# A change to a kernel

A Trainium2 kernel in Tile. Each change is traced through the code before it is run; then its result is given, and at the end why.

## The inputs

From the reference program:

~~~python
D_MODEL = 1024
BATCH = 1
SEQ = 512
DEPTH = 1
MLA_HEADS = 8
MLA_Q_RANK = 384
MLA_KV_RANK = 256
MLA_NOPE_DIM = 64
MLA_ROPE_DIM = 32
MLA_V_DIM = 64
MLA_QK_DIM = MLA_NOPE_DIM + MLA_ROPE_DIM
FOX_HEADS = 8
FOX_HEAD_DIM = 64
FOX_WIDTH = FOX_HEADS * FOX_HEAD_DIM
MIX_WIDTH = MLA_HEADS * MLA_V_DIM + FOX_WIDTH
ROPE_THETA = 10000.0
BLOCK_Q = 128
IN_SPLITS = (MLA_Q_RANK, MLA_KV_RANK, MLA_ROPE_DIM, FOX_WIDTH, FOX_WIDTH, FOX_WIDTH, FOX_HEADS)
IN_WIDTH = sum(IN_SPLITS)
PEER_HEADS = 8
N_KEYS = 128
N_EXPERTS = N_KEYS * N_KEYS
PEER_QDIM = 256
PEER_HALF = PEER_QDIM // 2
PEER_TOPK = 16
PEER_CHUNK = 64
EPS = 1e-6
kernel_name = "hybrid_mla_fox_peer_adaln_layer"
_drawn_inputs = setup_inputs
def setup_inputs(seed: int = 0) -> dict:
    key = jax.random.key(seed)
    ks = jax.random.split(key, 24)
    f32 = jnp.float32
    D = D_MODEL
    def nrm(k, shape, scale):
        return jax.random.normal(k, shape, f32) * scale
    def gain(k, n):
        return 1.0 + 0.02 * jax.random.normal(k, (n,), f32)
    x = jax.random.normal(ks[0], (BATCH, SEQ, D), f32)
    c = jax.random.normal(ks[1], (BATCH, D), f32)
    offset = jax.random.randint(ks[2], (BATCH, 1), 0, 1024, dtype=jnp.int32)
    positions = (offset + jnp.arange(SEQ, dtype=jnp.int32)[None, :]).astype(jnp.int32)
    return {
        "x": x,
        "c": c,
        "positions": positions,
        "w_ada": nrm(ks[3], (D, 6 * D), 0.5 * D ** -0.5),
        "b_ada": nrm(ks[4], (6 * D,), 0.01),
        "norm1_g": gain(ks[5], D),
        "w_in": nrm(ks[6], (D, IN_WIDTH), D ** -0.5),
        "mla_qa_g": gain(ks[7], MLA_Q_RANK),
        "mla_kva_g": gain(ks[8], MLA_KV_RANK),
        "w_uq": nrm(ks[9], (MLA_Q_RANK, MLA_HEADS * MLA_QK_DIM), MLA_Q_RANK ** -0.5),
        "w_ukv": nrm(ks[10], (MLA_KV_RANK, MLA_HEADS * (MLA_NOPE_DIM + MLA_V_DIM)), MLA_KV_RANK ** -0.5),
        "mla_q_g": gain(ks[11], MLA_QK_DIM),
        "mla_k_g": gain(ks[12], MLA_QK_DIM),
        "fox_q_g": gain(ks[13], FOX_HEAD_DIM),
        "fox_k_g": gain(ks[14], FOX_HEAD_DIM),
        "b_f": 2.0 + 0.5 * jax.random.normal(ks[15], (FOX_HEADS,), f32),
        "w_o": nrm(ks[16], (MIX_WIDTH, D), MIX_WIDTH ** -0.5),
        "norm2_g": gain(ks[17], D),
        "w_pq": nrm(ks[18], (D, PEER_HEADS * PEER_QDIM), D ** -0.5),
        "sub_keys": nrm(ks[19], (PEER_HEADS, 2, N_KEYS, PEER_HALF), PEER_HALF ** -0.5),
        "peer_u": nrm(ks[20], (N_EXPERTS, D), D ** -0.5),
        "peer_v": nrm(ks[21], (N_EXPERTS, D), PEER_HEADS ** -0.5),
    }
def setup_inputs(seed=0):
    import zlib
    import numpy as np
    out = dict(_drawn_inputs(seed))
    spreads = {}
    factors = {'b_ada': 5.929,
     'norm1_g': 8.0,
     'mla_qa_g': 8.0,
     'mla_kva_g': 8.0,
     'mla_q_g': 8.0,
     'mla_k_g': 8.0,
     'fox_q_g': 8.0,
     'fox_k_g': 8.0,
     'b_f': 4.512,
     'norm2_g': 6.703}
    for name, (base, spread) in spreads.items():
        noise = np.random.default_rng([zlib.crc32(name.encode()), seed]).standard_normal(out[name].shape)
        drawn = base * np.exp(spread * noise) if base else spread * noise
        out[name] = __import__('jax').numpy.asarray(drawn.astype(out[name].dtype))
    for name, factor in factors.items():
        out[name] = (out[name] * factor).astype(out[name].dtype)
    return out
~~~

## The kernel

This version passes the check below. Parts that the changes do not touch are left out, as marked.

~~~python
import math
from contextlib import ExitStack
import numpy as np
import concourse.bass as bass
import concourse.bacc as bacc
import concourse.tile as tile
from concourse import mybir
from concourse.bass_utils import run_bass_kernel_spmd
F32 = mybir.dt.float32
F32R = mybir.dt.float32r
F16 = mybir.dt.float16
I32 = mybir.dt.int32
U16 = mybir.dt.uint16
AF = mybir.ActivationFunctionType
OP = mybir.AluOpType
AX = mybir.AxisListType
PSUM = bass.MemoryType.PSUM
P = 128
S = 512
D = 1024
KD = D // P
NT = S // P
H = 8
QR, KVR, ND, RD, VD = 384, 256, 64, 32, 64
QK = ND + RD
FD = 64
EPS = 1e-6
NK = 128
TOPK = 16
NE = NK * NK
PAIRS = [(a, b) for a in range(TOPK) for b in range(TOPK) if (a + 1) * (b + 1) <= TOPK]
NP = len(PAIRS)
BIG = 1e30
# ... lines 34 to 44 stand in the diff
        nb = TOPK // (a + 1)
        a2 = a
        while a2 < TOPK and TOPK // (a2 + 1) == nb:
            a2 += 1
        runs.append((col, a, a2 - a, nb))
        col += (a2 - a) * nb
        a = a2
    return runs
def pipe(tasks, lag=1):
    live, tasks, n = [], iter(tasks), 0
    while True:
        t = next(tasks, None)
        if t is not None:
            live.append((n, t))
        elif not live:
            return
        for s, g in reversed(live):
            if (n - s) % lag == 0 and next(g, live) is live:
                live = [x for x in live if x[1] is not g]
        n += 1
        yield
class Layer:
    def __init__(self, ctx, tc, I, out):
# ... lines 68 to 74 stand in the diff
        self.wk = pool("wk", 2)
        self.ps = pool("ps", 8, space=PSUM)
        self.dr = pool("dr", 1, space=bass.MemoryType.DRAM)
    def bank(self, shape=(P, 512), name="bank"):
        return self.ps.tile(list(shape), F32, name=name, tag="bank")
    def k4(self, shape, name, dt=F32):
        return self.k4p.tile(list(shape), dt, name=name, tag="k4")
    def k3(self, shape, name, dt=F32):
# ... lines 83 to 102 stand in the diff
            pb = self.bank()
            for j in range(n):
                self.nc.tensor.transpose(pb[:rows, j * P:(j + 1) * P], srcs[j0 + j], self.ident)
            evac(j0, n, pb[:rows, :n * P].rearrange("p (n t) -> p n t", n=n))
    def ecopy(self, dst, src, i=0):
        if i % 2:
            self.nc.vector.tensor_copy(dst, src)
        else:
            self.nc.scalar.copy(dst, src)
    def into(self, dst, i=0):
        return lambda j, n, p: self.ecopy(dst[:, j:j + n, :], p, i + j // 4)
    def scaled(self, dst, a, b=None):
        def f(j, n, p):
            for q in range(n):
                d, s, x = dst[:, j + q, :], p[:, q, :], j + q
                if x % 2:
                    if b is None:
                        self.nc.vector.tensor_scalar(d, s, a[:, x:x + 1], None, op0=OP.mult)
                    else:
                        self.nc.vector.tensor_scalar(d, s, a[:, x:x + 1], b[:, x:x + 1], op0=OP.mult, op1=OP.add)
                else:
                    self.nc.scalar.activation(d, s, AF.Identity, scale=a[:, x:x + 1],
                                              bias=0.0 if b is None else b[:, x:x + 1])
        return f
    def mm(self, pb, lhs, rhs, kd):
        for k in range(kd):
            self.nc.tensor.matmul(pb, lhs(k), rhs(k), start=(k == 0), stop=(k == kd - 1))
    def setup(self):
        nc, cp, I = self.nc, self.cp, self.I
        v = nc.vector
        self.csb = cp.tile([P, KD], F32, name="csb")
        nc.sync.dma_start(self.csb, I["c"])
        self.cols = cp.tile([P, 6 * KD], F32, name="cols")
        nc.sync.dma_start(self.cols, I["cols"])
# ... lines 137 to 142 stand in the diff
        v.tensor_scalar(self.ident, jp, 0.0, None, op0=OP.is_equal)
        self.tri = cp.tile([P, P], F32, name="tri")
        v.tensor_scalar(self.tri, jp, 0.0, None, op0=OP.is_ge)
        self.ones = cp.tile([P, P], F32, name="ones")
        v.memset(self.ones, 1.0)
        self.mask = cp.tile([P, S], F32, name="mask")
# ... lines 149 to 171 left out
    def rope_tables(self):
        nc, cp, I = self.nc, self.cp, self.I
# ... lines 174 to 192 left out
        for _ in range(3):
# ... lines 194 to 201 left out
        for src, dst in ((r, sn), (rc, cs)):
# ... lines 203 to 206 left out
        for j, name in enumerate("qk"):
            g1 = rg[:, j * RD:j * RD + hf][:, None, :].to_broadcast([P, NT, hf])
            g2 = rg[:, j * RD + hf:(j + 1) * RD][:, None, :].to_broadcast([P, NT, hf])
            c = cp.tile([P, NT, RD], F32, name="rc_" + name)
            s = cp.tile([P, NT, RD], F32, name="rs_" + name)
            v.tensor_tensor(out=c[:, :, :hf], in0=cs, in1=g1, op=OP.mult)
            v.tensor_tensor(out=c[:, :, hf:], in0=cs, in1=g2, op=OP.mult)
            v.scalar_tensor_tensor(out=s[:, :, :hf], in0=sn, scalar=-1.0, in1=g2, op0=OP.mult, op1=OP.mult)
            v.tensor_tensor(out=s[:, :, hf:], in0=sn, in1=g1, op=OP.mult)
            self.rope[name] = (c, s)
    def load(self, out, in_):
# ... lines 218 to 245 stand in the diff
                                               in1=self.cols[:, gain * KD:][:, cs], op0=OP.add, op1=OP.mult)
    def mod_row(self, j, name, row):
        nc = self.nc
        t = self.k4([P, D], name)
        self.mods[name] = t
# ... lines 251 to 258 stand in the diff
            nc.vector.tensor_tensor(out=t[:, c], in0=pb, in1=b, op=OP.add)
    def normed_T(self, dst, x, a, b):
        nc = self.nc
# ... lines 262 to 268 stand in the diff
    def weights(self, name, src=None):
        if name not in self.wt:
            self.wt[name] = self.wload(self.I[name] if src is None else src)
        return self.wt[name]
    def hidden(self, i, T):
        T["hT"] = self.k4([P, KD, P], "hT")
        x = self.k4([P, D], "x")
        if i < 2:
            self.nc.sync.dma_start(x, self.I["x"][i * P:(i + 1) * P, :])
        else:
            self.load(x, self.I["x"][i * P:(i + 1) * P, :])
        yield from self.normed_T(T["hT"], x, self.mods["a1"], self.mods["b1"])
    def latent_q(self, i, T):
# ... lines 282 to 293 stand in the diff
        nc, v = self.nc, self.nc.vector
# ... lines 295 to 306 stand in the diff
        T.update(kpe=kf[:, :RD], fl=kf[:, RD:], sspe=ss[:, 2:3])
        yield
        T["lT"] = self.k3([P, 5, P], "lT")
        self.transposes([cl[:, k * P:(k + 1) * P] for k in range(5)], self.scaled(T["lT"], self.latg))
        self.forget(i, T)
    def forget(self, i, T):
        nc = self.nc
        v = nc.vector
        z, e, s2, pl = (self.sm([P, H], x) for x in ("fz", "fe", "fs", "fp"))
# ... lines 316 to 318 left out
        v.tensor_scalar(s2, e, 2.0, None, op0=OP.add)
# ... lines 320 to 328 left out
        pb = self.bank()
# ... lines 330 to 332 left out
        T["fcum"] = self.sm([P, H], "fcum", bufs=NT)
        v.tensor_copy(T["fcum"], pb[:, :H])
    def mla_tile(self, i, T):
        wuq, wkv = self.weights("w_uq"), self.weights("w_ukv")
        nc = self.nc
        v, g = nc.vector, nc.gpsimd
        lT = T["lT"]
# ... lines 340 to 349 stand in the diff
        q3 = [p[:, :HQ * QK].rearrange("p (h d) -> p h d", h=HQ) for p in pq]
        ss, rs = self.sm([P, 2, H], "ssa"), self.sm([P, 2, H], "rsa")
        qa, ka = self.k3([P, H, QK], "qa"), self.k3([P, H, QK], "ka")
        for a in range(2):
            nc.scalar.activation(qa[:, a * HQ:(a + 1) * HQ], q3[a], AF.Square)
        nc.scalar.activation(ka[:, :, :ND], k3, AF.Square)
# ... lines 356 to 362 stand in the diff
        v.tensor_tensor(out=ka[:, :, :ND], in0=k3, in1=rs[:, 1][:, :, None].to_broadcast([P, H, ND]), op=OP.mult)
        hf = RD // 2
        bc = lambda t, n: t[:, None, :].to_broadcast([P, H, n])
        c, s = (t[:, i] for t in self.rope["q"])
        t1, t2 = self.sm([P, H, RD], "t1", bufs=1), self.sm([P, H, RD], "t2", bufs=1)
        x = qa[:, :, ND:]
# ... lines 369 to 374 left out
        k1, k2 = self.sm([P, RD], "k1"), self.sm([P, RD], "k2")
# ... lines 376 to 384 left out
    def head_transposes(self, dst, src, rows, gain):
        def ev(j, n, p):
            if gain is None:
                self.nc.vector.tensor_copy(dst[:, j:j + n, :], p)
            else:
                self.nc.scalar.activation(dst[:, j:j + n, :], p, AF.Identity, scale=gain)
        self.transposes([src[:, h, :] for h in range(H)], ev, rows)
    def fox_qk(self, i, T, j):
# ... lines 393 to 405 stand in the diff
        nc.gpsimd.tensor_copy(f[:, :, FD + 1 - j], T["fcum"])
        name = ("Kb", "Qb")[j]
        T[name] = self.k4([FD + 2, H, P], name)
        self.head_transposes(T[name], f, FD + 2, self.qcol_b if j else None)
# ... lines 410 to 416 stand in the diff
        nc, v = self.nc, self.nc.vector
        n = (i + 1) * P
        Q, K = (("Qa", "Ka"), ("Qb", "Kb"))[g]
        A = T[i].setdefault("att", {})
        if h == 0:
            A[g] = self.sm([P, H], "amn", bufs=4), self.sm([P, H], "asm", bufs=4)
        mn, sm = A[g]
        ps = self.bank()
# ... lines 425 to 456 left out
        self.transposes([o[:, k * P:(k + 1) * P] for k in range(4)], self.into(T[i]["oT"][:, 4 * g:4 * g + 4, :], g))
    def heads(self, i, T):
        return [self.head(i, T, g, h) for g in range(2) for h in range(H)]
    def out_proj(self, i, T, half):
        nc = self.nc
        if half == 0:
            self.x[i] = self.k4([P, D], "x1")
            self.load(self.x[i], self.I["x"][i * P:(i + 1) * P, :])
# ... lines 465 to 471 stand in the diff
        if half == 1:
            nc.sync.dma_start(self.xd[i], self.x[i])
        yield
    def queries(self, group, T, c):
        nc = self.nc
# ... lines 477 to 493 stand in the diff
        yield
        for a in range(len(group)):
            pb = self.bank()
# ... lines 497 to 517 stand in the diff
        if i == group[0]:
            T[i]["h2T"] = [self.k4([P, KD // 2, len(group) * P], "h2T") for _ in range(2)]
        hT, a = T[group[0]]["h2T"], group.index(i)
        yield from self.normed_T(full, self.x[i], self.mods["a2"], self.mods["b2"])
        for q in range(2):
            nc.gpsimd.tensor_copy(hT[q][:, :, a * P:(a + 1) * P], full[:, q * 4:(q + 1) * 4, :])
        if i == SPARSE:
            self.h2 = self.k4([P, KD, P], "h2")
# ... lines 526 to 528 left out
    def dense_h2(self):
        nc = self.nc
        self.hhi, self.hlo = ([self.k4([P, 2, ND_T], x, F32R) for _ in range(4)] for x in ("hhi", "hlo"))
        for i in DENSE:
# ... lines 533 to 535 left out
            for q in range(4):
                hi, lo, src = self.hhi[q][:, :, t:t + P], self.hlo[q][:, :, t:t + P], h[:, 2 * q:2 * q + 2]
                nc.scalar.copy(hi, src)
                nc.vector.tensor_tensor(out=lo, in0=src, in1=hi, op=OP.subtract)
    def top16(self, src, scratch, vals, idx):
        v = self.nc.vector
        v.max(out=vals[:, :8], in_=src)
        v.max_index(out=idx[:, :8], in_max=vals[:, :8], in_values=src)
# ... lines 544 to 587 stand in the diff
        e = self.k3([P, 3, P], "e")
        ei = self.sm([P, 2, P], "ei", I32, bufs=1)
        v.tensor_scalar(ei[:, 0], ids, 7, None, op0=OP.logical_shift_right)
        v.tensor_scalar(ei[:, 1], ids, NK - 1, None, op0=OP.bitwise_and)
        v.tensor_copy(e[:, :2], ei)
        nc.scalar.activation(e[:, 2], gate, AF.Copy, scale=GSCALE)
        eT = self.k3([P, 3, P], "eT")
        pb = self.bank()
        for q in range(3):
            nc.tensor.transpose(pb[:, q * P:(q + 1) * P], e[:, q], self.ident)
        v.tensor_copy(eT.rearrange("p a b -> p (a b)"), pb[:, :3 * P])
        t0 = DENSE.index(i) * P
        e16 = self.sm([P, 4, P], "e16", F16, bufs=1)
        v.tensor_copy(e16[:, :3], eT[:, :3])
# ... lines 602 to 608 stand in the diff
                v.tensor_tensor(out=o12[:, 0], in0=self.io16, in1=bc(0), op=OP.is_equal)
                v.tensor_tensor(out=o12[:, 1], in0=self.io16, in1=bc(1), op=OP.is_equal)
                v.tensor_tensor(out=hl[:, 0], in0=o12[:, 0], in1=bc(2), op=OP.mult)
                nc.gpsimd.tensor_tensor(out=hl[:, 1], in0=o12[:, 0], in1=bc(3), op=OP.mult)
                for t4 in range(0, OT, 4):
                    pb = self.bank()
                    for t in range(4):
                        for z in range(2):
                            nc.tensor.matmul(pb[:, t * P:(t + 1) * P], o12[:, 1, :, t4 + t], hl[:, z, :, t4 + t],
                                             start=(z == 0), stop=(z == 1))
                    nc.scalar.activation(st[:, :, q + t4:q + t4 + 4].rearrange("p i t -> p t i"),
# ... lines 620 to 626 stand in the diff
                                          in_offset=bass.IndirectOffsetOnAxis(ap=ids[:, k:k + 1], axis=0))
        return t
    def sparse_steps(self, ids, gate):
        nc = self.nc
        v = nc.vector
        n = H * TOPK
        a = self.cp.tile([P, n], F32, name="sact")
        w = self.cp.tile([P, n], F32, name="swgt")
# ... lines 635 to 637 left out
        for b in range(0, n + TOPK, TOPK):
            for q in range(TOPK):
# ... lines 640 to 645 left out
                if b:
# ... lines 647 to 653 left out
                    yield
            if b < n:
                s = slice(b, b + TOPK)
                nc.scalar.activation(w[:, s], a[:, s], AF.Gelu_apprx_tanh)
                v.tensor_tensor(out=w[:, s], in0=w[:, s], in1=gate[:, s], op=OP.mult)
    def split(self, src, name):
        nc = self.nc
        hi, lo = self.k4(src.shape, name + "hi", F32R), self.k4(src.shape, name + "lo", F32R)
# ... lines 662 to 690 stand in the diff
        for k in range(KD):
            hh, hl = self.hhi[k // 2][:, k % 2, :], self.hlo[k // 2][:, k % 2, :]
# ... lines 693 to 718 stand in the diff
        nc.sync.dma_start(x, self.xd[i])
        for half, p in enumerate(parts):
            cs = slice(half * 512, (half + 1) * 512)
            nc.vector.tensor_tensor(out=y[:, cs], in0=p, in1=g2[:, cs], op=OP.mult)
            nc.gpsimd.tensor_tensor(out=y[:, cs], in0=y[:, cs], in1=x[:, cs], op=OP.add)
        nc.sync.dma_start(self.out[i * P:(i + 1) * P, :], y)
    def build(self):
        nc = self.nc
# ... lines 727 to 733 stand in the diff
            for _ in g:
                pass
        def base(group):
            self.wt = {}
            each = lambda f, *a: [f(i, T[i], *a) for i in group]
            return (each(self.latent_q) + each(self.latent_k) + each(self.fox_qk, 0) + each(self.mla_tile)
                    + each(self.fox_qk, 1) + each(self.fox_v))
        def hiddens(group):
            return [self.hidden(i, T[i]) for i in group]
        def outs(group):
            return [self.out_proj(i, T[i], half) for half in range(2) for i in group]
        def seconds(group):
            return [self.hidden2(i, group, T) for i in group]
        def scores(group):
            for i in range(4):
                yield self.queries(group, T, i)
        def gates(group):
            yield from self.choose(group, T)
            for i in group:
                if i in DENSE:
                    yield from self.gate_matrix(i, *self.chosen[i])
        def weave(main, fill, n):
            for _ in main:
                for _ in range(n):
                    next(fill, None)
            run(fill)
# ... lines 760 to 792 stand in the diff
    a = lambda t: np.asarray(t)
    kp = lambda w: A(a(w).reshape(-1, P, w.shape[-1]).transpose(1, 0, 2))
    w_in = a(w_in)
    b = np.cumsum([0, QR, KVR, RD, H * FD, H * FD, H * FD, H])
    part = [w_in[:, b[j]:b[j + 1]] for j in range(7)]
    cols = lambda w, n: A(a(w).reshape(KD, P, -1, n).transpose(2, 1, 0, 3))
    kv = a(w_ukv).reshape(KVR, H, 2, ND).transpose(0, 2, 1, 3).reshape(KVR, 2 * H * ND)
    ba = a(b_ada).reshape(6, D)
# ... lines 801 to 821 left out
def kernel(**inputs):
    arrays = layout(**inputs)
    nc = bacc.Bacc("TRN2", target_bir_lowering=False, num_devices=1)
    I = {n: nc.dram_tensor("in_" + n, v.shape, mybir.dt.from_np(v.dtype), kind="ExternalInput").ap()
# ... lines 826 to 831 left out
~~~

## The check

Each version is built for the chip and then run in the instruction-level simulator with its race detector on. The run must end, and the outputs must be finite and agree with the reference within bounds. A version can fail by a data race, a semaphore race, a deadlock, NaN or inf, wrong values, a read of memory that it has not written, or a refusal by the build. The simulator fills memory that was never written with NaN and refuses most reads of bytes that still belong to an earlier tile. Tile gives a tile its slot at its first write; tiles of one tag take their slots in the order in which the code first writes them, while other ready work may be reordered; a deadlock over slots is found when the kernel is built. The race detector takes semaphore waits and drains, with what follows from them, as order. Queue order serves between TensorE's matmuls and transposes, except in the row-tile case below; on another engine it does not order a compute instruction's write after an earlier compute instruction's read, whatever the distance. It also counts as data races, when nothing orders them, two engines on one PSUM bank and 32-partition quadrant, reads included; two matmuls from different row tiles of one tiling mode into one bank and quadrant; and two Pool instructions in which different Q7 cores both read or both write the same 16 partitions, the cores being counted from each operand's start partition. A wait on an engine's compute instruction covers its earlier compute instructions. Most reads of SBUF or PSUM bytes last written under another tensor's name are refused, padding included.

## Change 1, to the kernel above

~~~diff
--- before.py
+++ after.py
@@ -34,11 +34,12 @@
 SPARSE = 3
 DENSE = [0, 1, 2]
 ND_T = len(DENSE) * P
-GT = 32
+GT = 16
 NG = ND_T // GT
 GI = 8
 GSCALE = 4096.0
 OT = 8
+AHEAD = 14
 def pair_runs():
     runs, col, a = [], 0, 0
     while a < TOPK:
@@ -68,7 +69,7 @@
         self.tc, self.nc, self.I, self.out = tc, tc.nc, I, out
         pool = lambda name, bufs=1, **k: ctx.enter_context(tc.tile_pool(name=name, bufs=bufs, **k))
         self.cp = pool("cp")
-        self.w16 = pool("w16", 3)
+        self.w8p = pool("w8", 6)
         self.k4p = pool("k4", 23)
         self.k3p = pool("k3", 6)
         self.k2p = pool("k2", 7)
@@ -83,20 +84,15 @@
         return self.k3p.tile(list(shape), dt, name=name, tag="k3")
     def k2(self, shape, name, dt=F32):
         return self.k2p.tile(list(shape), dt, name=name, tag="k2")
-    def big(self, shape, name, dt=F32):
-        return self.w16.tile(list(shape), dt, name=name, tag="w")
+    def w8(self, shape, name, dt=F32):
+        return self.w8p.tile(list(shape), dt, name=name, tag="w")
     def sm(self, shape, name, dt=F32, bufs=None):
         return self.wk.tile(list(shape), dt, name=name, tag=name, **({"bufs": bufs} if bufs else {}))
-    def rsqrt(self, out, ss, n, inv, tag):
-        v = self.nc.vector
-        nx, y, t = (self.sm([P, n], x + tag) for x in ("nx", "ry", "rt"))
-        v.tensor_scalar(nx, ss, inv, EPS, op0=OP.mult, op1=OP.add)
-        v.tensor_scalar(y.bitcast(I32), nx.bitcast(I32), -0.5, float(0x5F3759DF), op0=OP.mult, op1=OP.add)
-        v.tensor_scalar(nx, nx, -0.5, None, op0=OP.mult)
-        for it in range(3):
-            v.tensor_tensor(out=t, in0=y, in1=y, op=OP.mult)
-            v.tensor_tensor(out=t, in0=t, in1=nx, op=OP.mult)
-            v.scalar_tensor_tensor(out=out if it == 2 else y, in0=t, scalar=1.5, in1=y, op0=OP.add, op1=OP.mult)
+    def rsqrt(self, out, ss, n, inv):
+        g = self.nc.gpsimd
+        t = self.sm([P, 16], "rst", bufs=4)[:, :n]
+        g.tensor_scalar(t, ss, inv, EPS, op0=OP.mult, op1=OP.add)
+        g.tensor_tensor(out=out, in0=t, in1=self.mhalf[:, :n], op=OP.pow)
     def transposes(self, srcs, evac, rows=P):
         for j0 in range(0, len(srcs), 4):
             n = min(4, len(srcs) - j0)
@@ -137,6 +133,8 @@
         nc.scalar.activation(self.csb, self.csb, AF.Silu)
         self.x = [None] * NT
         self.mods = {}
+        self.mhalf = cp.tile([P, 16], F32, name="mhalf")
+        v.memset(self.mhalf, -0.5)
         jp = self.k4([P, P], "jp")
         nc.gpsimd.iota(jp, pattern=[[1, P]], base=0, channel_multiplier=-1, allow_small_or_imprecise_dtypes=True)
         self.ident = cp.tile([P, P], F32, name="ident")
@@ -218,28 +216,35 @@
         with self.tc.issue_after(self.last_load.ins):
             self.nc.sync.dma_start(out, in_)
     def wload(self, src):
-        w = self.big(src.shape, "w")
-        self.last_load = self.nc.sync.dma_start(w, src)
-        return w
-    def mod_sums(self, j, half):
+        kd, n = src.shape[1:]
+        step = min(4, 2048 // n)
+        parts = []
+        for k in range(0, kd, step):
+            w = self.w8([P, min(step, kd - k), n], "w")
+            self.last_load = self.nc.sync.dma_start(w, src[:, k:min(kd, k + step), :])
+            parts.append(w)
+        return lambda k: parts[k // step][:, k % step, :]
+    def mod_sums(self, w, n=KD):
         v = self.nc.vector
-        w = self.wload(self.I["w_ada"][j, half])
         acc = self.k3([P, 512], "macc")
-        v.tensor_scalar(acc, w[:, 0], self.csb[:, 0:1], None, op0=OP.mult)
-        for k in range(1, KD):
-            v.scalar_tensor_tensor(out=acc, in0=w[:, k], scalar=self.csb[:, k:k + 1], in1=acc, op0=OP.mult, op1=OP.add)
+        v.tensor_scalar(acc, w(0), self.csb[:, 0:1], None, op0=OP.mult)
+        for k in range(1, n):
+            v.scalar_tensor_tensor(out=acc, in0=w(k), scalar=self.csb[:, k:k + 1], in1=acc, op0=OP.mult, op1=OP.add)
         return acc
-    def mod_cols(self, j, name, bias, gain=None):
-        nc = self.nc
-        t = self.cp.tile([P, KD], F32, name=name)
-        self.mods[name] = t
+    def mod_cols(self, j, name, bias, gain=None, n=KD):
+        nc = self.nc
+        t = self.mods[name] = self.mods.get(name) or self.cp.tile([P, KD], F32, name=name)
         for half in range(2):
-            acc = self.mod_sums(j, half)
+            w = self.wload(self.I["w_ada"][j, half])
+            acc = self.mod_sums(w, n)
             yield
             pb = self.bank()
             cs = slice(half * 4, half * 4 + 4)
             for q in range(4):
-                nc.tensor.matmul(pb[:, q:q + 1], acc[:, q * P:(q + 1) * P], self.ones[:, 0:1], start=True, stop=True)
+                qs = slice(q * P, (q + 1) * P)
+                for k in range(n, KD):
+                    nc.tensor.matmul(pb[:, q:q + 1], w(k)[:, qs], self.csb[:, k:k + 1], start=(k == n), stop=False)
+                nc.tensor.matmul(pb[:, q:q + 1], acc[:, qs], self.ones[:, 0:1], start=(n == KD), stop=True)
             nc.vector.tensor_tensor(out=t[:, cs], in0=pb[:, :4], in1=self.cols[:, bias * KD:][:, cs], op=OP.add)
             if gain is not None:
                 nc.vector.scalar_tensor_tensor(out=t[:, cs], in0=t[:, cs], scalar=1.0,
@@ -251,8 +256,8 @@
         for half in range(2):
             c = slice(half * 512, (half + 1) * 512)
             b = self.k3([P, 512], name + "b")
+            acc = self.mod_sums(self.wload(self.I["w_ada"][j, half]))
             self.load(b, self.I["rows"][row:row + 1, c].to_broadcast([P, 512]))
-            acc = self.mod_sums(j, half)
             yield
             pb = self.bank()
             nc.tensor.matmul(pb, self.ones, acc, start=True, stop=True)
@@ -262,7 +267,7 @@
         h = self.k4([P, D], "xn")
         ss, rstd = self.sm([P, 1], "nss"), self.sm([P, 1], "nrs")
         nc.scalar.activation(h, x, AF.Square, accum_out=ss)
-        self.rsqrt(rstd, ss, 1, 1.0 / D, "n")
+        self.rsqrt(rstd, ss, 1, 1.0 / D)
         nc.vector.tensor_scalar(h, x, rstd, None, op0=OP.mult)
         yield
         self.transposes([h[:, k * P:(k + 1) * P] for k in range(KD)], self.scaled(dst, a, b))
@@ -282,12 +287,12 @@
         nc, v = self.nc, self.nc.vector
         w = self.weights("w_c0")
         pq = self.bank()
-        self.mm(pq[:, :QR], lambda k: T["hT"][:, k, :], lambda k: w[:, k, :], KD)
+        self.mm(pq[:, :QR], lambda k: T["hT"][:, k, :], lambda k: w(k), KD)
         T["cl"] = cl = self.k3([P, QR + KVR], "cl")
         T["ssl"] = ss = self.sm([P, 3], "ssl", bufs=NT)
         rs = self.sm([P, 1], "rslq")
         nc.scalar.activation(cl[:, :QR], pq[:, :QR], AF.Square, accum_out=ss[:, 0:1], scale=QR ** -0.5)
-        self.rsqrt(rs, ss[:, 0:1], 1, 1.0, "lq")
+        self.rsqrt(rs, ss[:, 0:1], 1, 1.0)
         v.tensor_scalar(cl[:, :QR], pq[:, :QR], rs, None, op0=OP.mult)
         yield
     def latent_k(self, i, T):
@@ -295,12 +300,12 @@
         n1 = KVR + RD + H
         w = self.weights("w_c1")
         pk = self.bank()
-        self.mm(pk[:, :n1], lambda k: T["hT"][:, k, :], lambda k: w[:, k, :], KD)
+        self.mm(pk[:, :n1], lambda k: T["hT"][:, k, :], lambda k: w(k), KD)
         cl, ss = T["cl"], T["ssl"]
         kf, rs = self.sm([P, RD + H], "kf", bufs=NT), self.sm([P, 1], "rslk")
         v.tensor_copy(kf, pk[:, KVR:n1])
         nc.scalar.activation(cl[:, QR:], pk[:, :KVR], AF.Square, accum_out=ss[:, 1:2], scale=KVR ** -0.5)
-        self.rsqrt(rs, ss[:, 1:2], 1, 1.0, "lk")
+        self.rsqrt(rs, ss[:, 1:2], 1, 1.0)
         v.tensor_scalar(cl[:, QR:], pk[:, :KVR], rs, None, op0=OP.mult)
         t = self.sm([P, RD], "kpsq")
         nc.scalar.activation(t, kf[:, :RD], AF.Square, accum_out=ss[:, 2:3])
@@ -340,10 +345,10 @@
         HQ = H // 2
         pq = [self.bank() for _ in range(2)]
         for a in range(2):
-            self.mm(pq[a][:, :HQ * QK], lambda k: lT[:, k, :], lambda k: wuq[:, k, a * HQ * QK:(a + 1) * HQ * QK], 3)
+            self.mm(pq[a][:, :HQ * QK], lambda k: lT[:, k, :], lambda k: wuq(k)[:, a * HQ * QK:(a + 1) * HQ * QK], 3)
         pk, pv = self.bank(), self.bank()
-        self.mm(pk, lambda k: lT[:, 3 + k, :], lambda k: wkv[:, k, :H * ND], 2)
-        self.mm(pv, lambda k: lT[:, 3 + k, :], lambda k: wkv[:, k, H * ND:], 2)
+        self.mm(pk, lambda k: lT[:, 3 + k, :], lambda k: wkv(k)[:, :H * ND], 2)
+        self.mm(pv, lambda k: lT[:, 3 + k, :], lambda k: wkv(k)[:, H * ND:], 2)
         T["V"] = self.k4([P, 2, H, VD], "V")
         nc.scalar.copy(T["V"][:, 0].rearrange("p h d -> p (h d)"), pv)
         k3 = pk.rearrange("p (h d) -> p h d", h=H)
@@ -356,7 +361,7 @@
         v.tensor_reduce(out=ss[:, 0], in_=qa, axis=AX.X, op=OP.add)
         v.tensor_reduce(out=ss[:, 1], in_=ka[:, :, :ND], axis=AX.X, op=OP.add)
         v.tensor_scalar(ss[:, 1], ss[:, 1], T["sspe"], None, op0=OP.add)
-        self.rsqrt(rs.rearrange("p a h -> p (a h)"), ss.rearrange("p a h -> p (a h)"), 2 * H, 1.0 / QK, "a")
+        self.rsqrt(rs.rearrange("p a h -> p (a h)"), ss.rearrange("p a h -> p (a h)"), 2 * H, 1.0 / QK)
         for a in range(2):
             hs = slice(a * HQ, (a + 1) * HQ)
             v.tensor_tensor(out=qa[:, hs], in0=q3[a], in1=rs[:, 0, hs][:, :, None].to_broadcast([P, HQ, QK]), op=OP.mult)
@@ -393,13 +398,13 @@
         nc, v = self.nc, self.nc.vector
         w = self.weights(("w_fk", "w_fq")[j])
         pb = self.bank()
-        self.mm(pb, lambda k: T["hT"][:, k, :], lambda k: w[:, k, :], KD)
+        self.mm(pb, lambda k: T["hT"][:, k, :], lambda k: w(k), KD)
         p3 = pb.rearrange("p (h d) -> p h d", h=H)
         f = self.k3([P, H, FD + 2], "f")
         ss, rs = self.sm([P, H], "ssb"), self.sm([P, H], "rsb")
         nc.scalar.activation(f[:, :, :FD], p3, AF.Square)
         v.tensor_reduce(out=ss, in_=f[:, :, :FD], axis=AX.X, op=OP.add)
-        self.rsqrt(rs, ss, H, 1.0 / FD, "h")
+        self.rsqrt(rs, ss, H, 1.0 / FD)
         v.tensor_tensor(out=f[:, :, :FD], in0=p3, in1=rs[:, :, None].to_broadcast([P, H, FD]), op=OP.mult)
         yield
         nc.gpsimd.memset(f[:, :, FD + j:FD + 1 + j], 1.0)
@@ -410,7 +415,7 @@
     def fox_v(self, i, T):
         w = self.weights("w_fv")
         pb = self.bank()
-        self.mm(pb, lambda k: T["hT"][:, k, :], lambda k: w[:, k, :], KD)
+        self.mm(pb, lambda k: T["hT"][:, k, :], lambda k: w(k), KD)
         self.nc.scalar.copy(T["V"][:, 1].rearrange("p h d -> p (h d)"), pb)
         yield
     def head(self, i, T, g, h):
@@ -465,7 +470,7 @@
         w = self.weights(f"w_o{half}", self.I["w_o"][half])
         cs = slice(half * 512, (half + 1) * 512)
         pb = self.bank()
-        self.mm(pb, lambda k: T["oT"][:, k, :], lambda k: w[:, k, :], KD)
+        self.mm(pb, lambda k: T["oT"][:, k, :], lambda k: w(k), KD)
         t = self.k2([P, 512], "og")
         nc.vector.tensor_tensor(out=t, in0=pb, in1=self.mods["g1"][:, cs], op=OP.mult)
         nc.gpsimd.tensor_tensor(out=self.x[i][:, cs], in0=self.x[i][:, cs], in1=t, op=OP.add)
@@ -477,17 +482,13 @@
         n = len(group) * P
         G = T[group[0]]
         hT = G["h2T"]
-        if c % 2 == 0:
-            G["R", c // 2] = (self.sm([P, len(group), 4, 2, TOPK], "tv", bufs=4),
-                              self.sm([P, len(group), 4, 2, TOPK], "ti", U16, bufs=4))
-        tv, ti = G["R", c // 2]
         w = self.weights(f"w_pq{c}", self.I["w_pq"][c])
         keys = self.k2([P, 4, NK], "keys")
         self.load(keys, self.I["keys"][c])
         qT = self.k4([P, 4, n], "qpT")
         for j in range(4):
             pb = self.bank()
-            self.mm(pb[:, :n], lambda k: w[:, k, j * P:(j + 1) * P], lambda k: hT[k // 4][:, k % 4, :], KD)
+            self.mm(pb[:, :n], lambda k: w(k)[:, j * P:(j + 1) * P], lambda k: hT[k // 4][:, k % 4, :], KD)
             self.ecopy(qT[:, j, :], pb[:, :n], j)
             if j < 3:
                 yield
@@ -497,21 +498,23 @@
             for j in range(4):
                 nc.tensor.matmul(pb[:, j * NK:(j + 1) * NK], qT[:, j, a * P:(a + 1) * P], keys[:, j, :],
                                  start=True, stop=True)
-            sc = self.k2([P, 4, NK], "sc")
+            i = group[a]
+            sc = T[i]["sc", c] = self.k2([P, 4, NK], "sc")
             nc.scalar.copy(sc.rearrange("p a b -> p (a b)"), pb)
-            for j in range(4):
-                s2 = self.sm([P, NK], "sc2", bufs=1)
-                h, z = 2 * (c % 2) + j // 2, j % 2
-                self.top16(sc[:, j, :], s2, tv[:, a, h, z], ti[:, a, h, z])
-    def choose(self, group, T):
-        R = [T[group[0]]["R", hh] for hh in range(2)]
-        ids, gate = (self.cp.tile([P, len(group), H, TOPK], dt, name=x + str(group[0]))
-                     for x, dt in (("ids", I32), ("gate", F32)))
-        for hh, (tv, ti) in enumerate(R):
-            yield from self.select(tv, ti, ids, gate, hh, len(group))
-        f = lambda t, a: t[:, a].rearrange("p h k -> p (h k)")
-        for a, i in enumerate(group):
-            self.chosen[i] = f(ids, a), f(gate, a)
+    def best(self, i, T, c):
+        if c == 0:
+            T["tv"] = self.sm([P, H, 2, TOPK], "tv", bufs=2)
+            T["ti"] = self.sm([P, H, 2, TOPK], "ti", U16, bufs=2)
+        for j in range(4):
+            s2 = self.sm([P, NK], "sc2", bufs=1)
+            h, z = 2 * c + j // 2, j % 2
+            self.top16(T["sc", c][:, j, :], s2, T["tv"][:, h, z], T["ti"][:, h, z])
+    def choose(self, i, T):
+        ids, gate = (self.cp.tile([P, H, TOPK], dt, name=x + str(i)) for x, dt in (("ids", I32), ("gate", F32)))
+        for hh in range(2):
+            hs = slice(4 * hh, 4 * hh + 4)
+            yield from self.select(T["tv"][:, hs], T["ti"][:, hs], ids[:, hs], gate[:, hs])
+        self.chosen[i] = tuple(t.rearrange("p h k -> p (h k)") for t in (ids, gate))
     def hidden2(self, i, group, T):
         nc = self.nc
         full = self.k4([P, KD, P], "h2Tt")
@@ -544,44 +547,42 @@
         v.match_replace(out=scratch, in_to_replace=vals[:, :8], in_values=src, imm_value=-3e38)
         v.max(out=vals[:, 8:], in_=scratch)
         v.max_index(out=idx[:, 8:], in_max=vals[:, 8:], in_values=scratch)
-    def select(self, tv, ti, ids, gate, hh, ng):
-        nc = self.nc
-        v = nc.vector
-        R = ng * 4
-        t1 = self.sm([P, R, 2, TOPK], "tif", bufs=1)
-        v.tensor_copy(t1.rearrange("p r z k -> p (r z k)"), ti.rearrange("p a h z k -> p (a h z k)"))
+    def select(self, tv, ti, ids, gate):
+        nc = self.nc
+        v, g = nc.vector, nc.gpsimd
+        R = 4
+        t1 = self.sm([P, R, 2, TOPK], "tif")
+        v.tensor_copy(t1.rearrange("p r z k -> p (r z k)"), ti.rearrange("p h z k -> p (h z k)"))
         v.tensor_scalar(t1[:, :, 0, :], t1[:, :, 0, :], float(NK), None, op0=OP.mult)
-        cand, cid = self.sm([P, R, NP], "cand", bufs=1), self.sm([P, R, NP], "cid", bufs=1)
-        tv = tv.rearrange("p a h z k -> p (a h) z k")
-        for col, a, na, nb in pair_runs():
-            for src, dst in ((tv, cand), (t1, cid)):
+        cand, cid = self.sm([P, R, NP], "cand"), self.sm([P, R, NP], "cid")
+        for eng, src, dst in ((v, tv, cand), (g, t1, cid)):
+            for col, a, na, nb in pair_runs():
                 for q in range(1 if nb == 1 else na):
                     n = na if nb == 1 else nb
                     i0 = src[:, :, 0, a:a + n] if nb == 1 else src[:, :, 0, a + q:a + q + 1].to_broadcast([P, R, n])
                     i1 = src[:, :, 1, 0:1].to_broadcast([P, R, n]) if nb == 1 else src[:, :, 1, :n]
                     c0 = col + q * n
-                    v.tensor_tensor(out=dst[:, :, c0:c0 + n], in0=i0, in1=i1, op=OP.add)
+                    eng.tensor_tensor(out=dst[:, :, c0:c0 + n], in0=i0, in1=i1, op=OP.add)
+        yield
         ts, tp = self.sm([P, R, TOPK], "ts"), self.sm([P, R, TOPK], "tp", U16)
-        tpf, idf = self.sm([P, R, TOPK], "tpf", bufs=1), self.sm([P, R, TOPK], "idf", bufs=1)
+        tpf, idf = self.sm([P, R, TOPK], "tpf"), self.sm([P, R, TOPK], "idf")
         c2 = self.sm([P, NP], "c2")
         for r in range(R):
             self.top16(cand[:, r], c2, ts[:, r], tp[:, r])
         v.tensor_copy(tpf, tp)
+        yield
+        gs, tg = self.sm([P, R], "gs"), self.sm([P, R, TOPK], "tg")
+        g.tensor_tensor(out=tg, in0=ts, in1=ts[:, :, 0:1].to_broadcast([P, R, TOPK]), op=OP.subtract)
+        nc.scalar.activation(tg, tg, AF.Exp)
         for r in range(R):
             for k in range(TOPK):
                 v.scalar_tensor_tensor(out=c2, in0=self.io[:, :NP], scalar=tpf[:, r, k:k + 1], in1=cid[:, r],
                                        op0=OP.is_equal, op1=OP.mult, accum_out=idf[:, r, k:k + 1])
             yield
-        for a in range(ng):
-            v.tensor_copy(ids[:, a, 4 * hh:4 * hh + 4, :], idf[:, 4 * a:4 * a + 4, :])
-        gs, tg = self.sm([P, R], "gs"), self.sm([P, R, TOPK], "tg", bufs=1)
-        v.tensor_tensor(out=tg, in0=ts, in1=ts[:, :, 0:1].to_broadcast([P, R, TOPK]), op=OP.subtract)
-        nc.scalar.activation(tg, tg, AF.Exp)
+        v.tensor_copy(ids, idf)
         v.tensor_reduce(out=gs, in_=tg, axis=AX.X, op=OP.add)
         v.reciprocal(gs, gs)
-        for a in range(ng):
-            v.tensor_tensor(out=gate[:, a, 4 * hh:4 * hh + 4, :], in0=tg[:, 4 * a:4 * a + 4, :],
-                            in1=gs[:, 4 * a:4 * a + 4][:, :, None].to_broadcast([P, 4, TOPK]), op=OP.mult)
+        g.tensor_tensor(out=gate, in0=tg, in1=gs[:, :, None].to_broadcast([P, R, TOPK]), op=OP.mult)
     def gate_matrix(self, i, ids, gate):
         nc = self.nc
         v = nc.vector
@@ -602,7 +603,7 @@
         v.tensor_tensor(out=e16[:, 3], in0=eT[:, 2], in1=e16[:, 2], op=OP.subtract)
         g16 = lambda t: t.rearrange("p (j t) -> p j t", t=OT)
         for c in range(P // GT):
-            st = self.big([P, NK, GT], "gst")
+            st = self.w8([P, NK, GT], "gst")
             for q in range(0, GT, OT):
                 o12, hl = (self.k4([P, 2, NK, OT], x, F16) for x in ("o12", "ohl"))
                 bc = lambda z: e16[:, z, c * GT + q:c * GT + q + OT][:, None, :].to_broadcast([P, NK, OT])
@@ -620,7 +621,7 @@
                                          pb.rearrange("p (t i) -> p t i", t=4), AF.Copy, scale=1.0 / GSCALE)
                 yield
             g = t0 // GT + c
-            nc.sync.dma_start(self.G[:, g], st)
+            nc.sync.dma_start(self.G[:, :, g].rearrange("b j i t -> j b i t"), st.rearrange("j (b i) t -> j b i t", i=GI))
     def gather(self, table, ids, k):
         t = self.k4([P, D], "gat")
         self.nc.gpsimd.indirect_dma_start(out=t, out_offset=None, in_=self.I[table],
@@ -662,29 +663,25 @@
         nc.scalar.copy(hi, src)
         nc.vector.tensor_tensor(out=lo, in0=src, in1=hi, op=OP.subtract)
         return hi, lo
-    def dense(self, sparse):
-        st = {}
+    def dense(self):
+        self.ge = {}
         self.acc = None
         self.dense_h2()
-        for b in range(NK + 1):
-            if b < NK:
-                st[b] = self.dense_u(b)
-            if b:
-                self.dense_v(b - 1, *st.pop(b - 1))
-            for _ in range(2):
-                next(sparse, None)
-        for _ in sparse:
-            pass
-        return self.acc
+        for b in range(AHEAD):
+            self.dense_u(b)
+            yield
+        u = AHEAD
+        for b in range(NK):
+            self.dense_v(b)
+            if u < NK and (b % 2 or u < b + 3):
+                self.dense_u(u)
+                u += 1
+            yield
     def dense_u(self, b):
         nc, I = self.nc, self.I
         pe = nc.tensor
-        ut, vt = self.k4([P, KD, P], "ut"), self.k4([P, D], "vt")
+        ut = self.k4([P, KD, P], "ut")
         self.load(ut, I["peer_uT"][b])
-        self.load(vt, I["peer_v"][b * P:(b + 1) * P, :])
-        if b % GI == 0:
-            self.gt = self.big([P, NG, GI, GT], "gt")
-            nc.sync.dma_start(self.gt, self.G[:, :, b:b + GI, :])
         uh, ul = self.split(ut, "u")
         pa = self.bank()
         A = pa[:, :ND_T]
@@ -693,26 +690,39 @@
             pe.matmul(A, uh[:, k, :], hh, start=(k == 0), stop=False)
             pe.matmul(A, uh[:, k, :], hl, start=False, stop=False)
             pe.matmul(A, ul[:, k, :], hh, start=False, stop=(k == KD - 1))
-        if b % 2 == 0:
-            self.ge2 = self.k3([P, 2, ND_T], "ge")
-        ge = self.ge2[:, b % 2]
-        nc.scalar.activation(ge, A, AF.Gelu_apprx_tanh)
-        grp = lambda t: t.rearrange("p (g t) -> p g t", g=NG)
-        nc.vector.tensor_tensor(out=grp(ge), in0=grp(ge), in1=self.gt[:, :, b % GI, :], op=OP.mult)
+        if b < AHEAD // 5 * 5:
+            if b % 5 == 0:
+                self.geb = self.w8([P, 5, ND_T], "ge5")
+            self.ge[b] = self.geb[:, b % 5]
+        else:
+            self.ge[b] = self.k3([P, ND_T], "ge")
+        nc.scalar.activation(self.ge[b], A, AF.Gelu_apprx_tanh)
+    def dense_v(self, b):
+        nc, I = self.nc, self.I
+        if b % GI == 0:
+            self.gt = [self.w8([P, NG // 2, GI, GT], "gt") for _ in range(2)]
+            for z in range(2):
+                nc.sync.dma_start(self.gt[z], self.G[b // GI, :, z * (NG // 2):(z + 1) * (NG // 2)])
+        vt = self.k4([P, D], "vt")
+        self.load(vt, I["peer_v"][b * P:(b + 1) * P, :])
+        vh, vl = self.split(vt, "v")
+        ge = self.ge.pop(b)
+        w = self.k3([P, ND_T], "gw")
+        grp = lambda t: t.rearrange("p (z g t) -> p z g t", z=2, t=GT)
+        for z in range(2):
+            nc.vector.tensor_tensor(out=grp(w)[:, z], in0=grp(ge)[:, z], in1=self.gt[z][:, :, b % GI, :], op=OP.mult)
         whl = self.k3([P, 2, ND_T], "whl", F32R)
         wh, wl = whl[:, 0], whl[:, 1]
-        nc.scalar.copy(wh, ge)
-        nc.vector.tensor_tensor(out=wl, in0=ge, in1=wh, op=OP.subtract)
-        return (wh, wl) + self.split(vt, "v")
-    def dense_v(self, b, wh, wl, vh, vl):
+        nc.scalar.copy(wh, w)
+        nc.vector.tensor_tensor(out=wl, in0=w, in1=wh, op=OP.subtract)
         if self.acc is None:
             self.acc = [[self.bank(name="acc") for _ in range(2)] for _ in DENSE]
         for t in range(len(DENSE)):
             ts = slice(t * P, (t + 1) * P)
             for w, v in ((wh, vh), (wh, vl), (wl, vh)):
                 for half in range(2):
-                    self.nc.tensor.matmul(self.acc[t][half], w[:, ts], v[:, half * 512:(half + 1) * 512],
-                                          start=(b == 0 and w is wh and v is vh), stop=(b == NK - 1 and w is wl))
+                    nc.tensor.matmul(self.acc[t][half], w[:, ts], v[:, half * 512:(half + 1) * 512],
+                                     start=(b == 0 and w is wh and v is vh), stop=(b == NK - 1 and w is wl))
     def finish(self, i, parts, g2):
         nc = self.nc
         y, x = self.k4([P, D], "fy"), self.k4([P, D], "fx")
@@ -727,7 +737,8 @@
         self.setup()
         T = [{} for _ in range(NT)]
         self.hd = {i: self.dr.tile([P, KD, P], F32, name=f"hd{i}") for i in DENSE}
-        self.G = self.dr.tile([P, NG, NK, GT], F32, name="G")
+        self.G = self.dr.tile([NK // GI, P, NG, GI, GT], F32, name="G")
+        self.g2d = self.dr.tile([1, D], F32, name="g2d")
         self.xd = [self.dr.tile([P, D], F32, name=f"xd{i}") for i in range(NT)]
         self.chosen = {}
         def run(g):
@@ -760,33 +771,62 @@
         def seq(*gs):
             for g in gs:
                 yield from g
-        mods = lambda *a: pipe([a[0] for a in a])
-        run(self.mod_cols(0, "b1", 0))
-        run(self.mod_cols(1, "a1", 1, 4))
-        run(pipe(hiddens([0, 1]), 1))
+        def weave(main, fill, n, skip=0):
+            for m, _ in enumerate(main):
+                if m >= skip:
+                    for _ in range(n):
+                        next(fill, None)
+            run(fill)
+        def spread(g, n):
+            for _ in g:
+                for _ in range(n):
+                    yield
+        def tops(i):
+            for c in range(4):
+                self.best(i, T[i], c)
+                yield
+        def gates(i):
+            yield from self.choose(i, T[i])
+            if i in DENSE:
+                yield from self.gate_matrix(i, *self.chosen[i])
+        def spill():
+            nc.sync.dma_start(self.g2d, self.mods["g2"][0:1, :])
+            yield
+        h0, h1 = hiddens([0, 1])
+        self.mods["a1"], self.mods["b1"] = (self.cp.tile([P, KD], F32, name=x) for x in ("a1", "b1"))
+        run(self.mod_cols(0, "b1", 0, n=4))
+        next(h0)
+        next(h1)
+        run(self.mod_cols(1, "a1", 1, 4, n=4))
+        run(h0)
+        run(h1)
         weave(seq(pipe(base([0, 1]), 2), pipe(self.heads(0, T) + self.heads(1, T), 2)),
-              seq(self.mod_row(2, "g1", 0), self.mod_cols(3, "b2", 2), self.mod_cols(4, "a2", 3, 5)), 1)
+              seq(self.mod_row(2, "g1", 0), self.mod_cols(3, "b2", 2), self.mod_cols(4, "a2", 3, 5),
+                  self.mod_row(5, "g2", 1), spill()), 1)
         self.wt = {}
         run(pipe(outs([0, 1]) + seconds([0, 1]), 2))
-        run(seq(*scores([0, 1])))
+        weave(seq(*scores([0, 1])), spread(pipe([tops(0), tops(1)]), 4), 1, 6)
         run(pipe(hiddens([2, 3]), 1))
-        fill = gates([0, 1])
-        weave(seq(pipe(base([2, 3]), 2), pipe(self.heads(2, T), 2)), fill, 1)
+        fill = seq(gates(0), gates(1))
+        weave(seq(pipe(base([2, 3]), 2), pipe(self.heads(2, T) + self.heads(3, T), 2)), fill, 1)
         self.wt = {}
-        run(pipe(outs([2]) + seconds([2]), 1))
-        run(seq(*scores([2])))
-        weave(pipe(self.heads(3, T), 2), gates([2]), 1)
-        self.wt = {}
-        run(pipe(outs([3]) + seconds([3]), 1))
-        run(seq(*scores([3])))
-        run(gates([3]))
+        run(pipe(outs([2, 3]) + seconds([2, 3]), 2))
+        weave(seq(*scores([2, 3])), spread(tops(2), 4), 1, 6)
+        run(seq(gates(2), tops(3), gates(3)))
+        dense = self.dense()
         sparse = self.sparse_steps(*self.chosen[SPARSE])
-        run(self.mod_row(5, "g2", 1))
-        acc = self.dense(sparse)
-        g2 = self.mods["g2"]
+        n = 0
+        for _ in dense:
+            n += 1
+            if n > AHEAD:
+                for _ in range(2):
+                    next(sparse, None)
+        run(sparse)
+        g2 = self.k4([P, D], "g2r")
+        nc.sync.dma_start(g2, self.g2d.to_broadcast([P, D]))
         self.finish(SPARSE, [self.y[:, :512], self.y[:, 512:]], g2)
         for t, i in enumerate(DENSE):
-            self.finish(i, acc[t], g2)
+            self.finish(i, self.acc[t], g2)
 def layout(x, c, positions, w_ada, b_ada, norm1_g, w_in, mla_qa_g, mla_kva_g, w_uq, w_ukv, mla_q_g, mla_k_g,
            fox_q_g, fox_k_g, b_f, w_o, norm2_g, w_pq, sub_keys, peer_u, peer_v):
     A = np.ascontiguousarray
~~~

### Trace

1. The hunks, in order.
 - Constants: GT 32 to 16, so NG = 24; AHEAD = 14.
 - Pools: `w16` with 3 slots becomes `w8` with 6; `k4` 23, `k3` 6 and `k2` 7 are unchanged.
 - `rsqrt`: now on Pool through `rst` and `mhalf`.
 - `wload`: splits a weight into parts and returns a function.
 - `mod_sums`, `mod_cols`, `mod_row`: DVE/PE split, and load order.
 - Projections: `w[:, k, :]` becomes `w(k)`.
 - `queries`/`best`/`choose`/`select`: top-16 moved out, per-tile `tv`/`ti`, some work on Pool.
 - `gate_matrix`: `gst` in `w8`, new DRAM layout for `G`.
 - `dense`, `dense_u`, `dense_v`: u runs ahead by AHEAD; `ge` in `w8` (five per tile) or `k3`; `gw` and `whl` in `k3`; `gt` as two tiles.
 - `build`: `g2d` spill, new order of groups.

2. `wload` parts. For `[P, 8, 512]`, `step = min(4, 4) = 4`: two parts of 4·512·4 = 8192 B. `w_uq` (3 by 768): step 2, parts of 2 and 1. `w_ukv` (2 by 1024): one part. Six slots of 8 KiB equal three of 16 KiB. Does a weight hold slots across a circular need? Each base weight is read only in the first segment of its two tasks, and the woven `mod_row` reads its parts at once, so early parts release independently of later ones. Closed.

3. `mod_cols` with n=4: DVE sums k 0..3 into `acc`; PE adds k 4..7 with `start=(k == n)` and then the `ones` matmul with stop. For n=KD the loop is empty and the last matmul has start. Each column q begins its own group and finishes before q+1 starts, so clearing the bank's bits harms no open group. The values hold.

4. `rsqrt`: operands are `t`, `ss` and `self.mhalf`, all in SBUF; `mhalf` is memset in `setup` before any use. `ss` comes from ACT accumulators or DVE reduces in SBUF. n is at most 16, inside `[P, 16]`. No PSUM reaches Pool here. The Trainium skill does not say how `pow` behaves on Pool; nothing printed refuses it.

5. `k2` with held `sc` tiles, 7 slots. For scores([0,1]) the writes run keys0, sc0 twice, keys1, sc1 twice, keys2, sc2 twice, and so on. Each `queries` yields four times. The fill starts at m=6 with best(0,0), then at m=10 best(0,1) and best(1,0). The eighth tile waits for keys0, the ninth for sc0 of tile 0, both already consumed by earlier instructions. For scores([2,3]) `tops(3)` comes after: four sc of tile 3 stay, plus sc3 of tile 2, keys3 and at most sc2 of tile 2, which is 7. It fits, and `gates(2)` prints no `k2` use.

6. `select`: `cid` on Pool from `t1`, `cand` on DVE from `tv`; run widths are as before with R=4. `gate` is written on Pool and `ids` on DVE, each under its own name and both `hs` halves covered. Tile supplies the waits. `G` is written as `[b, j, g, i, t]` and read as `self.G[b // GI, :, z*12:(z+1)*12]`, shape `[P, 12, 8, 16]`, matching `gt` at 12·8·16·4 = 6144 B. `grp` splits 384 into z=2, g=12, t=16: consistent.

7. PSUM in the dense part: six `acc` banks are first written in `dense_v(0)`, leaving two of eight for `pa`. No slot shortage there.

8. `k3` in the dense part. Which tiles are live? `AHEAD // 5 * 5` = 10. `dense_u(0..9)` put `ge` into two `w8` tiles. `dense_u(10..13)` go to `self.ge[b] = self.k3([P, ND_T], "ge")`: four of six `k3` slots. Those are read only at `ge = self.ge.pop(b)` in `dense_v(10..13)`.

9. First trips of the main loop.
 - b=0: `dense_v(0)` takes `gw` and `whl`, filling slots 5 and 6. The test `b % 2 or u < b + 3` is 0 or 14 < 3, so no u.
 - b=1: `gw` and `whl` again, after those of b=0 release. Then b%2 = 1, so `dense_u(14)` writes another `k3` `ge`. Held: ge10..ge14, five slots.
 - b=2: `dense_v(2)` writes `gw` into the sixth slot. `whl` then needs a seventh.

10. Can any of the six release without `whl`(2)? `gw`(2) is read by `nc.scalar.copy(wh, w)` and by `in0=w, in1=wh`, both writing `whl`, so `gw`(2) stays until `whl`(2) has a slot. ge10 releases only after `dense_v(10)`, which writes its own `gw` and `whl` later in the same tag. Tag order is code order, so those cannot take slots before `whl`(2). The earlier `gw`/`whl` of b=0 and b=1 are already gone. The wait is circular.

11. Might the count be off? The middle trip b=9 would hold ge10..ge18, nine tiles, since u rises at every odd b; the shortage grows past any rounding. Each tile of the tag takes one slot whatever its size, and `pool("k3", 6)` is an unchanged line. Could the `w8` tiles cover these? Only for b < 10; ge14 fails that test.

12. `w8` in the same stretch: two `ge5` and two `gt`, four of six; at b=8 two more `gt` can follow. No shortage.

13. The `g2d` spill writes row 0 of `mods["g2"]`, which the `ones` matmul makes equal on all partitions; the later broadcast reads it under the same DRAM name. Sound.

14. Weighing: the places up to the dense loop close on the printed lines, with Pool `pow` the least supported. The `k3` shortage at b=2 is independent of schedule, since seven tiles must coexist in six slots. The forecast is a slot deadlock found as the kernel is built.

Verdict before the run: it deadlocks (chance of passing: 4 in 100).

### Result

The version deadlocked.

~~~text
DeadlockException: Deadlock detected!
Tile gt_7481 (needed by I-7483, InstDMACopy from kernel.py::705) is waiting for a slot of tag 'w' of pool 'w8' (bufs=6); all of that tag's slots are held by ge5_6134, ge5_6295, gt_6557, gt_6558, gt_7023, gt_7024.
Tile whl_6620 (needed by I-6621, InstTensorCopy from kernel.py::716) is waiting for a slot of tag 'k3' of pool 'k3' (bufs=6); all of that tag's slots are held by ge_6456, ge_6489, ge_6522, ge_6555, gw_6617, scr_6600.
Tile bank_6873 (needed by I-6874, InstMatmult from kernel.py::690) is waiting for a slot of tag 'bank' (without tag= or offset=, a tile's tag is its name) of pool 'ps' (bufs=8); all of that tag's slots are held by acc_6573, acc_6574, acc_6575, acc_6576, acc_6577, acc_6578, bank_6647, bank_6760.
Tile vlo_6913 (needed by I-6915, InstTensorTensor from kernel.py::664) is waiting for a slot of tag 'k4' of pool 'k4' (bufs=23); all of that tag's slots are held by h2_4677, hhi_6065, hhi_6066, hhi_6067, hhi_6068, hlo_6069, hlo_6070, hlo_6071, hlo_6072, uhi_6869, ulo_6870, vhi_6613, vhi_6686, vhi_6726, vhi_6799, vhi_6839, vhi_6912, vlo_6614, vlo_6687, vlo_6727, vlo_6800, vlo_6840, vt_6910.
If the tiles on a line above must be live at the same time, raise bufs= for their tag or give some of them another tag.
  line 868, in kernel: with tile.TileContext(nc) as tc, ExitStack() as ctx:
~~~

## Trying a fix

Steps 8 to 10 found it, one trip late: `scr_6600`, likely the sparse steps' lasting scratch, joins `ge_6456`, `ge_6489`, `ge_6522`, `ge_6555` and `gw_6617`, so `whl_6620` starves at b=1. Lookahead `ge` must leave `k3`; five-block `w8` tiles can carry all of it.

~~~diff
--- before.py
+++ after.py
@@ -691,10 +691,7 @@
             pe.matmul(A, uh[:, k, :], hl, start=False, stop=False)
             pe.matmul(A, ul[:, k, :], hh, start=False, stop=(k == KD - 1))
-        if b < AHEAD // 5 * 5:
-            if b % 5 == 0:
-                self.geb = self.w8([P, 5, ND_T], "ge5")
-            self.ge[b] = self.geb[:, b % 5]
-        else:
-            self.ge[b] = self.k3([P, ND_T], "ge")
+        if b % 5 == 0:
+            self.geb = self.w8([P, 5, ND_T], "ge5")
+        self.ge[b] = self.geb[:, b % 5]
         nc.scalar.activation(self.ge[b], A, AF.Gelu_apprx_tanh)
     def dense_v(self, b):
~~~

`k3` then carries only `scr`, `gw` and `whl`. In `w8`, three `ge5` tiles and two `gt` precede the fourth `ge5` at b=3: exactly six. The first `ge5` ends at `dense_v(4)`, and the b=8 `gt` pair makes five live; later trips need no more than six. No pool grows. What remains is a later fault hidden by the deadlock, such as `pow` on Pool or a race, which the build alone did not test. Chance of passing: 76 in 100.

The patched version passed the check.

The run confirms that, for the check (the patched version was not run on a chip), moving the lookahead `ge` into `w8` cures the slot fault. "must leave `k3`" is too strong: a shorter lookahead or, if SBUF has room, more `k3` slots could also serve. The owner of `scr_6600` stays a guess at left-out lines. The lookahead is kept; some early `gt` prefetch is given up, since at b=3 `w8` is full.

## Why change 1 failed

The stated check decides it: a tile holds one slot, whatever its size, from its first write to its last use, and the tiles of a tag are first written in code order, so work whose own tiles of that tag come later cannot free a slot for the one that waits. Before the change, u ran one block ahead and two blocks shared one `ge2` tile, so few `k3` tiles were live at once. The blocked lines on `w`, `bank` and `k4` are likely downstream.

On a chip. The build stops while the instructions are being ordered, so no program exists and nothing reaches a chip.

The trace in hindsight. Steps 8 to 10 decided it.

Step 9 is false in "`gw` and `whl` again, after those of b=0 release" for b=1: that `whl` never gets a slot, so neither ge14 nor the `gw` of b=2 reaches `k3`, and "Held: ge10..ge14, five slots" is false too. Step 10 is false in "The earlier `gw`/`whl` of b=0 and b=1 are already gone": those of b=1 are not. Step 14's "at b=2" should be b=1. Without `scr` the count at b=2 would still be seven.

Steps 7 and 12 count rightly. The doubt about Pool `pow` in steps 4 and 14 is settled for the check: the patched version keeps `pow` and passes.

To carry over. When a change lets a producer run ahead, count per tag the tiles that wait for a distant consumer, add each trip's temporaries that are live together and any scratch the interleaved generator keeps in that tag, and compare with `bufs`.
